# Two-layer network: state-space mixing, windowed pooling and squared-ReLU MLPs

A Trainium2 kernel in raw Bass, and a series of changes to it. Each change is traced through the code, then its result is given.

The kernel runs a state-space mixer, a pooling mixer and two MLPs over 256 tokens of 2048 channels, held in `x` as two row tiles of 128 partitions. TensorE multiplies with weights and activations that ScalarE rounds into a high part and VectorE completes with a low part, so in `products` each product is three matmuls into a PSUM bank. Weights pass through a ring of eight slots counted by `hi_ready`, `lo_ready` and `w_used`, and the middle chunks of each MLP run in a `Fori` loop on TensorE, ScalarE and VectorE. Between blocks VectorE, ScalarE and GpSimd normalize `x`, TensorE transposes it by quarters, and the result goes to `xT`. Synchronization is explicit: dependencies between engines, and between two instructions of one engine, are kept by semaphore counts such as `tr_lo`, `ln_vec[t]`, `x_norm[t]` or `gated`.

## The inputs

The reference program's inputs, by name, type and shape:

~~~text
x: float32 [1, 256, 2048]
ssd_in_proj: float32 [1, 2048, 10368]
ssd_conv_w: float32 [1, 5, 1, 6144]
ssd_conv_b: float32 [1, 6144]
ssd_dt_bias: float32 [1, 2, 64]
ssd_A_log: float32 [1, 2, 64]
ssd_D: float32 [1, 64]
ssd_norm_w: float32 [1, 4096]
ssd_out_proj: float32 [1, 4096, 2048]
pool_w: float32 [1, 4, 512, 512]
pool_b: float32 [1, 4, 512]
pool_scale: float32 [1, 2048]
mlp_w1: float32 [2, 2048, 8192]
mlp_w2: float32 [2, 8192, 2048]
ln_mix_g: float32 [2, 2048]
ln_mix_b: float32 [2, 2048]
ln_ffn_g: float32 [2, 2048]
ln_ffn_b: float32 [2, 2048]
~~~

## The kernel

This version passes the check below. Parts that the changes do not touch are left out, as marked.

~~~python
from contextlib import ExitStack
import concourse.bass as bass
from concourse import mybir
F32 = mybir.dt.float32
F32R = mybir.dt.float32r
ALU = mybir.AluOpType
ACT = mybir.ActivationFunctionType
P = 128
DM = 2048
T = 256
TT = T // P
DEPTH = 2
DI = 2 * DM
HD = 64
NH = DI // HD
NG = 8
HPG = NH // NG
TAPS = 5
PAD = TAPS // 2
DFF = 4 * DM
NB = 512
KT = DM // P
CT = NB // P
XS0, B0, DT0 = DI, 2 * DI, 2 * DI + 2 * NG * P
CH_B = DI // P
CK = 8
CHUNKS = DFF // (CK * P)
WINDOWS = (2, 4, 8, 16)
ALPHA = (2.0 * DEPTH) ** 0.25
EPS = 1e-5
TINY = 1e-30
MASKED = -1e30
RING = 8
RAW = 4
SUBK = 2
class Pos:
    def __init__(self, base, step=0, loop=None):
        self.base, self.step, self.loop = base, step, loop
# ... lines 39 to 45 left out
    def slot(self, n):
        assert self.step % n == 0
        return self.base % n
# ... lines 49 to 51 left out
class Bank:
    def __init__(self, tiles, free, full, need, filled, emptied):
        self.tiles, self.free, self.full = tiles, free, full
        self.need, self.filled, self.emptied = need, filled, emptied
def wait(eng, sem, pos):
    if pos.loop is None and pos.base <= 0:
        return
    eng.wait_ge(sem, pos.n)
Q_B0, S_B0 = 2, 0
Q_DT, S_DT = Q_B0 + 1, S_B0 + 8
Q_BC, S_BC = Q_DT + 1, S_DT + 2
Q_P0, S_P0 = Q_BC + 3, S_BC + 24
Q_P1, S_P1 = Q_P0 + 2, S_P0 + 16
Q_SSD, S_SSD = Q_P1 + 2, S_P1 + 16
Q_D3, S_D3 = Q_SSD + 3 * 8, S_SSD + 3 * 48
Q_M0, S_M0 = Q_D3 + 8, S_D3 + 16
Q_POOL, S_POOL = Q_M0 + 4 + 2 * (CHUNKS - 1), S_M0 + 32 * CHUNKS
Q_M1, S_M1 = Q_POOL + 4, S_POOL + 8
LAST_SSD = {0: 4, 2: 5, 3: 6, 4: 7}
TURN_BACK = 2
NORMED = [[0, 4, 4, 8, 12], [0, 4, 4, 8, 11]]
LN_BASE = [[0, 10, 20, 30], [0, 11, 21, 32]]
def build(nc, a, out):
    with ExitStack() as ctx:
        def sb(name, shape, dt=F32):
            return ctx.enter_context(nc.sbuf_tensor(name, shape, dt))
        def pb(name, shape):
            return ctx.enter_context(nc.psum_tensor(name, shape, F32))
        def sem(name):
            return ctx.enter_context(nc.semaphore(name))
# ... lines 82 to 115 left out
                for a_ in (area_d[:, 0:8 * P], spare[0][:], area_c[:, 0:8 * P], spare[1][:])]
        cvin = area_d[:, 8 * P:8 * P + CT * (T + 2 * PAD)].rearrange("p (j n) -> p j n", j=CT)
        bands = area_d[:, 0:4 * TT * T].rearrange("p (w s t) -> p w s t", w=4, s=TT)
        cur = sb("cur", [P, 2, T])
        scores = sb("scores", [P, TT, TT, P])
        cols = sb("cols", [P, 4, P])
        dtv = cols[:, 0:2, :].rearrange("p k t -> p (k t)")
        convw = sb("convw", [P, (DI + 2 * NG * P) // P, TAPS])
        convb = sb("convb", [P, (DI + 2 * NG * P) // P])
        normw = sb("normw", [P, DI // P])
        dskip = sb("dskip", [P, NH])
        dtp = sb("dtp", [P, 4])
        ss = sb("ss", [P, TT, 3])
# ... lines 129 to 136 left out
        fscr = nc.dram_tensor("f_scratch", (P, T), F32).ap()
        raw_in = [sem(f"raw_in{r}") for r in range(RAW)]
        hi_ready, lo_ready, w_used = sem("hi_ready"), sem("lo_ready"), sem("w_used")
        acc_full = [sem(f"acc_full{i}") for i in range(2)]
        acc_free = [[sem(f"acc_free{i}{t}") for t in range(TT)] for i in range(2)]
        xt_in = [sem(f"xt_in_part{c}") for c in range(4)]
        xt_hi, xt_lo, x_in = sem("xt_hi"), sem("xt_lo"), sem("x_in")
        ident_in, const_in, eps_set = sem("ident_in"), sem("const_in"), sem("eps_set")
        scores_set = sem("scores_set")
        tr_done, tr_hi, tr_lo = sem("tr_done"), sem("tr_hi"), sem("tr_lo")
        up_full, up_low, up_free, up_sq, up_hi, up_lo = (
            sem(n) for n in ("up_full", "up_low", "up_free", "up_sq", "up_hi", "up_lo"))
        alt_full = [sem(f"alt_full{i}") for i in range(2)]
# ... lines 150 to 180 left out
        def bank(q):
            if isinstance(q, Bank):
                return q
            p = q.slot(2)
            return Bank(acc[p], acc_free[p], acc_full[p], q.half(), q.half(), q.half() + 1)
        def alt_bank(i, n):
            return Bank(alt[i], alt_free[i], alt_full[i], n, n + 1, n + 1)
        in_w = a["in_proj"].rearrange("(k p) n -> p k n", p=P)
# ... lines 189 to 266 left out
        def _(pe):
            def rows(t):
                return slice(t * P, (t + 1) * P)
            def products(lhs, kts, t, q, s, first, last):
                bk = bank(q)
                if first:
                    wait(pe, bk.free[t], bk.need)
                dst = bk.tiles[t][:]
                for i, kt in enumerate(kts):
                    slot = (s + i // SUBK).slot(RING)
                    if t == 0 and i % SUBK == 0:
                        wait(pe, lo_ready, s + (i // SUBK + 1))
                    hi, lo = whi[:, slot, i % SUBK, :], wlo[:, slot, i % SUBK, :]
                    end = last and i == len(kts) - 1
                    pe.matmul(dst, lhs[1][:, kt, rows(t)], hi, start=first and i == 0, stop=False)
                    pe.matmul(dst, lhs[0][:, kt, rows(t)], hi, start=False, stop=False)
                    mm = pe.matmul(dst, lhs[0][:, kt, rows(t)], lo, start=False, stop=end)
                    if t == 1 and i % SUBK == SUBK - 1:
                        mm.then_inc(w_used, 1)
                    elif end:
                        mm.then_inc(bk.full, 1)
            def none(k):
                pass
            def wide(q, s, after=none, amid={}):
                for b in range(2):
                    for t in range(TT):
# ... lines 293 to 299 left out
                        after(2 * b + t)
            def down(q, s, after=none, kts=range(CK), n=0):
                for t in range(TT):
                    products(hT, kts, t, q, s, True, True)
                    after(2 * n + t)
            def turn_x(first, t, ready, quarters=range(4)):
                for i in quarters:
                    u = first + 4 * t + i
                    ready(t, i)
                    wait(pe, tr_lo, Pos(u - 1))
                    for k in range(CT):
                        mm = pe.transpose(tb[u % 2][:, k * P:(k + 1) * P],
                                          x[:, t, (CT * i + k) * P:(CT * i + k + 1) * P], ident[:])
                    mm.then_inc(tr_done, 1)
            def by_tiles(lhs, groups, amid=None):
                for t in range(TT):
# ... lines 316 to 320 left out
                            amid()
                            products(lhs, kts[n:], t, q, s + n // SUBK, n == 0, True)
                        else:
                            products(lhs, kts, t, q, s, True, True)
            def wide_renewed(q, s, first, ready):
                turn_x(first, 0, ready, (2, 3))
                products(xT, range(0, 8), 0, q, s, True, False)
                pe.wait_ge(tr_lo, first + 3)
                products(xT, range(8, 12), 0, q, s + 4, False, False)
                turn_x(first, 1, ready, (0, 1))
                products(xT, range(12, 16), 0, q, s + 6, False, True)
                turn_x(first, 1, ready, (2, 3))
                products(xT, range(0, 8), 1, q, s, True, False)
                pe.wait_ge(tr_lo, first + 8)
                products(xT, range(8, 16), 1, q, s + 4, False, True)
            def warm_up(n):
                pe.wait_ge(scores_set, 1)
                for _ in range(n):
                    pe.matmul(sbk[0][:], scores[:, 0, 0, :], scores[:].rearrange("p t m n -> p (t m n)"), start=True, stop=True)
# ... lines 340 to 344 left out
            def dt_group():
                pe.wait_ge(acc_free[Q_DT % 2][0], 1)
                dst = acc[Q_DT % 2][0][:, 0:T]
                for b in range(2):
                    pe.wait_ge(lo_ready, S_DT + b + 1)
                    slot = (S_DT + b) % RING
                    for i in range(8):
# ... lines 352 to 355 left out
                        mm = pe.matmul(dst, lo, xT[0][:, kt, :], start=False, stop=end)
                    mm.then_inc(w_used, 1)
            def turn_h(u, t):
                pe.wait_ge(squared, (u.times(2) + (t + 1)).n)
# ... lines 360 to 369 left out
            def score(g):
                pe.wait_ge(cur_done, (g + 1).n)
                wait(pe, gy_lo, g.times(4))
                for t in range(TT):
                    mm = pe.matmul(sbk[1][:, t * T:(t + 1) * T], cur[:, 0, rows(t)], cur[:, 1, :], start=True, stop=True)
# ... lines 375 to 409 left out
            def chain(g, k):
                if k == 1:
                    score(g)
                elif k == 3:
                    diag(g, 0)
                elif k == 4:
                    diag(g, 1)
                    off(g, 0)
                elif k == 5:
                    diag(g, 2)
                elif k == 6:
                    diag(g, 3)
                    off(g, 1)
# ... lines 423 to 461 left out
                def ready(t, j):
                    if t == 0 and j == 3:
                        pe.wait_ge(t0_gain_q3, i + 1)
                    else:
                        pe.wait_ge(ln_vec[t], LN_BASE[t][i] + 8 + j)
# ... lines 467 to 479 left out
            def up(u, s):
                for i in range(KT // SUBK):
# ... lines 482 to 488 left out
                    for m in range(CT):
# ... lines 490 to 494 left out
                        if m == CT - 1:
                            mm.then_inc(w_used, 1)
                        elif end:
                            mm.then_inc(up_full, 1)
            def first_chunk(q, s, u, n, first_group):
# ... lines 500 to 509 left out
                for i in range(2):
                    down(alt_bank(i, n), s + (24 + 4 * i))
            def mlp_chunk(q, s, u, n, last=False):
                for p in (q, q + 1):
                    for t in range(TT):
# ... lines 515 to 532 left out
            def mlp(q0, s0, layer, i, first):
                u0, v0, n0, last = 2 * layer, 2 * (CHUNKS - 1) * layer, CHUNKS * layer, CHUNKS - 1
                first_chunk(Pos(q0), Pos(s0), Pos(u0), Pos(n0), (first, x_ready(i)))
                with pe.Fori(0, CHUNKS - 2) as c:
                    mlp_chunk(Pos(q0 + 4, 2, c), Pos(s0 + 32, 32, c), Pos(v0, 2, c), Pos(n0 + 1, 1, c))
                mlp_chunk(Pos(q0 + 2 + 2 * last), Pos(s0 + 32 * last), Pos(v0 + 2 * (last - 1)), Pos(n0 + last), last=True)
            mlp(Q_M0, S_M0, 0, 0, 0)
            def pool_x(g):
                if g < 3:
                    pe.wait_ge(ln_vec[0], LN_BASE[0][1] + 8 + g)
                else:
                    pe.wait_ge(t0_gain_q3, 2)
                pe.wait_ge(ln_act[1], 4 + g + 1)
                halo = WINDOWS[-1] // 2
                for u in (2 * g, 2 * g + 1):
                    pe.wait_ge(tr_lo, 8 + u - 3)
                    for k in range(2):
                        ch = 2 * u + k
# ... lines 551 to 556 left out
                        mm = pe.matmul(mix[u % 4][:, col + P + halo:col + T], lhs[1], bands[:, g, 1, P + halo:T],
                                       start=False, stop=True)
                    mm.then_inc(tr_done, 1)
            pe.wait_ge(bands_in, 16)
            for i in range(2):
# ... lines 562 to 566 left out
            for g, (q, s, kts) in enumerate(pool_groups):
                if g < 3:
                    pool_x(g + 1)
                pe.wait_ge(tr_lo, 8 + 2 * g + 2)
                products(xT, kts, 0, q, s, True, True)
            for q, s, kts in pool_groups[:3]:
# ... lines 573 to 578 left out
        def _(act):
            def split_hi(s):
                r = s.slot(RAW)
                act.wait_ge(raw_in[r], Pos(16 * (s.base // RAW + 1), 16 * s.step // RAW, s.loop).n)
                wait(act, w_used, s + (1 - RING))
                act.copy(whi[:, s.slot(RING)], raw[:, r]).then_inc(hi_ready, 1)
            def none(k):
                pass
            def blocks(s, n, subs, after=none, done=0):
                for b in range(n):
                    for i in range(subs):
                        if subs * b + i >= done:
                            split_hi(s + (subs * b + 4 + i))
                    for t in range(TT):
                        after(2 * b + t)
            def full(q, t, s_end):
                if t == 0:
                    act.wait_ge(acc_full[q.slot(2)], q.half().n)
                else:
                    act.wait_ge(w_used, s_end.n)
            def out_of_psum(q, t, s_end, dst, func, width=NB):
                full(q, t, s_end)
                act.activation(dst, acc[q.slot(2)][t][:, 0:width], func).then_inc(acc_free[q.slot(2)][t], 1)
            def hi_x(first, t, quarters=range(4)):
                for i in quarters:
                    u = first + 4 * t + i
                    act.wait_ge(tr_done, u + 1)
                    for k in range(CT):
                        kt = CT * i + k
                        hi = act.activation(xT[0][:, kt, t * P:(t + 1) * P], tb[u % 2][:, k * P:(k + 1) * P],
                                            ACT.Identity, bias=lnb[:, first // 16, kt:kt + 1])
                    hi.then_inc(tr_hi, 1)
            def pj_evac(q, s_end, t):
                out_of_psum(q, t, s_end, pj[:, t, :], ACT.Copy)
            def cvin_fill(k):
                act.wait_ge(cv_tr, (k + 1).n)
                for t in range(TT):
                    act.copy(cvin[:, :, PAD + t * P:PAD + (t + 1) * P],
                             tb[t][:].rearrange("p (j n) -> p j n", j=CT)).then_inc(cvin_full, 1)
            def silu_cv(k, dst):
                act.wait_ge(tap_done, (k + 1).times(TAPS * CT).n)
# ... lines 620 to 634 left out
            def gy_high(g):
                act.wait_ge(gy_tr, (g + 1).n)
                for k in range(CT):
                    w = normw[:, bass.ds(g.times(CT).n + k, 1)]
                    act.activation(hT[0][:, CT * g.slot(2) + k, :], sbk[k // 2][:, (k % 2) * T:(k % 2 + 1) * T],
                                   ACT.Copy, scale=w).then_inc(gy_hi, 1)
            def chain(g, k, zq=None, z_end=None):
                if k == 0:
                    cvin_fill(g + 4)
                elif k == 1:
                    silu_cv(g + 4, cv[:])
                    act.wait_ge(sc_done, (g + 1).n)
                    wait(act, off_done, g.times(2))
                    wait(act, m_done, g.times(4))
                    act.copy(scores[:].rearrange("p t j n -> p (t j n)"), sbk[1][:]).then_inc(sc_out, 1)
                    decay(g, 0)
                elif k == 2:
                    decay(g, 1)
                    act.wait_ge(back_tr, (g + 1).n)
                    wait(act, yd_done, g.times(4))
                    wait(act, xw_done, g.times(2))
                    wait(act, gy_skip, g.times(2))
                    for t in range(TT):
                        act.copy(xs[:, t, :], tb[t][:]).then_inc(xs_out, 1)
                elif k == 3:
                    wait(act, gated, g.times(2))
                    wait(act, sumsq, g.times(2))
                    out_of_psum(zq, 0, z_end, zs[:, 0, :], ACT.Copy)
                    split_hi(z_end + 4)
                    split_hi(z_end + 5)
                    out_of_psum(zq, 1, z_end, zs[:, 1, :], ACT.Copy)
                elif k == 4:
                    decay(g, 2)
                elif k == 5:
                    decay(g, 3)
                    for t in range(TT):
                        act.wait_ge(acc_free[zq.slot(2)][t], (zq.half() + 1).n)
                    act.activation(zs[:], zs[:], ACT.Silu).then_inc(z_silu, 1)
                    act.activation(warm[:], eps[:], ACT.Sqrt)
                    next_masks(g, (0, 1))
                elif k == 6:
                    next_masks(g, (2,))
                elif k == 7:
                    next_masks(g, (3,))
                    act.wait_ge(gated, (g.times(2) + 2).n)
                    for t in range(TT):
                        act.activation(zs[:, t, :], gy[:, t, :], ACT.Square,
                                       accum_out=ss[:, t, 0:1]).then_inc(sumsq, 1)
                    for t in range(TT):
                        act.wait_ge(sumsq, (g.times(2) + (t + 1)).n)
                        act.activation(ss[:, t, 1:2], ss[:, t, 0:1], ACT.Sqrt, bias=eps[:],
                                       scale=1.0 / NB).then_inc(rooted, 1)
            def xs_group(q, s, g, prior=None, prior_z=None, done=0):
                def after(k):
                    if k == 2:
                        wait(act, off_done, g.times(2) + -1)
                        pj_evac(q, s + 8, 0)
                    if k == 3:
                        split_hi(s + 12)
                        split_hi(s + 13)
                    if prior is not None:
                        chain(prior, 4 + k, prior_z)
                    if k == 3:
                        wait(act, off_done, g.times(2))
                        pj_evac(q, s + 8, 1)
                        split_hi(s + 14)
                        split_hi(s + 15)
# ... lines 702 to 800 left out
            def quick_norm(i):
                act.wait_ge(ln_vec[1], LN_BASE[1][i] + 5)
                act.activation(mv[:, 1, 2:3], mv[:, 1, 1:2], ACT.Sqrt, bias=eps[:]).then_inc(ln_root[1], 1)
                act.wait_ge(ln_vec[1], LN_BASE[1][i] + 8)
                act.activation(x[:, 1, 3 * NB:], x[:, 1, 3 * NB:], ACT.Identity, bias=mv[:, 1, 4:5],
                               scale=mv[:, 1, 3:4]).then_inc(ln_act[1], 4)
# ... lines 807 to 872 left out
            def mlp(q0, s0, layer):
                v0, last = 2 * (CHUNKS - 1) * layer, CHUNKS - 1
                first_chunk(Pos(q0), Pos(s0), Pos(2 * layer))
                with act.Fori(0, CHUNKS - 2) as c:
                    mlp_chunk(Pos(s0 + 32, 32, c), Pos(v0, 2, c))
                mlp_chunk(Pos(s0 + 32 * last), Pos(v0 + 2 * (last - 1)), last=True)
# ... lines 879 to 886 left out
            for j in range(4):
                cs = slice(j * NB, (j + 1) * NB)
                act.wait_ge(ln_vec[1], LN_BASE[1][1] + 7 + j)
                act.activation(x[:, 1, cs], x[:, 1, cs], ACT.Copy, scale=mv[:, 1, 3:4]).then_inc(ln_act[1], 1)
            def hi_pool(g):
                for u in (2 * g, 2 * g + 1):
                    act.wait_ge(tr_done, 8 + u + 1)
                    act.copy(xT[0][:, 2 * u:2 * u + 2, :],
                             mix[u % 4][:].rearrange("p (k n) -> p k n", k=2)).then_inc(tr_hi, 1)
            hi_pool(0)
            split_hi(Pos(S_POOL + 4))
# ... lines 898 to 908 left out
        def _(dve):
            def split_lo(s):
                r, slot = s.slot(RAW), s.slot(RING)
                dve.wait_ge(hi_ready, (s + 1).n)
                dve.tensor_tensor(wlo[:, slot], raw[:, r], whi[:, slot].bitcast(F32), ALU.subtract).then_inc(lo_ready, 1)
            def none(k):
                pass
            def blocks(s, n, subs, after=none, done=0):
                for b in range(n):
                    for i in range(subs):
                        if subs * b + i >= done:
                            split_lo(s + (subs * b + 4 + i))
                    for t in range(TT):
                        after(2 * b + t)
            def full(q, t, s_end):
                if t == 0:
                    dve.wait_ge(bank(q).full, bank(q).filled.n)
                else:
                    dve.wait_ge(w_used, s_end.n)
            def lo_of(dst, src, hi, done):
                dve.tensor_tensor(dst, src, hi.bitcast(F32), ALU.subtract).then_inc(done, 1)
            def lo_x(first, t, i):
                u = first + 4 * t + i
                dve.wait_ge(tr_hi, u + 1)
                for k in range(CT):
                    kt, ts = CT * i + k, slice(t * P, (t + 1) * P)
                    lo = dve.scalar_tensor_tensor(xT[1][:, kt, ts], tb[u % 2][:, k * P:(k + 1) * P],
                                                  lnb[:, first // 16, kt:kt + 1], xT[0][:, kt, ts].bitcast(F32),
                                                  ALU.add, ALU.subtract)
                lo.then_inc(tr_lo, 1)
            def add_x(q, s_end, t, n, first=None, norm=False):
                full(q, t, s_end)
                bk = bank(q)
                cs, free = slice(n * NB, (n + 1) * NB), bk.free[t]
                if first is not None:
                    dve.wait_ge(x_norm[t], NORMED[t][first] + n + 1)
                    dve.scalar_tensor_tensor(x[:, t, cs], x[:, t, cs], ALPHA, bk.tiles[t][:],
                                             ALU.mult, ALU.add).then_inc(free, 1)
                else:
                    dve.tensor_tensor(x[:, t, cs], x[:, t, cs], bk.tiles[t][:], ALU.add).then_inc(free, 1)
                if norm:
                    dve.wait_ge(free, bk.emptied.n)
                    stats(t, n)
            def stats(t, n):
                dve.bn_stats(bst[:, t, n, :], x[:, t, n * NB:(n + 1) * NB]).then_inc(ln_vec[t], 1)
            def down(q, s, n, after=none, subs=4, first=None, norm=False, done=0):
                def both(t):
                    add_x(q, s + subs, t, n, first, norm)
                    after(2 * n + t)
                blocks(s, 1, subs, both, done)
            def set_pads():
                dve.memset(cvin[:, :, 0:PAD], 0.0).then_inc(pad_set, 1)
                dve.memset(cvin[:, :, PAD + T:PAD + T + PAD], 0.0).then_inc(pad_set, 1)
            def convolve(k, ch):
                dve.wait_ge(cvin_full, (k.times(2) + 2).n)
                n = k.times(TAPS * CT)
                for tap in range(TAPS):
                    for j in range(CT):
                        w = convw[:, bass.ds(ch.n + j, 1), tap]
                        src = cvin[:, j, tap:tap + T]
                        if tap == 0:
                            dve.tensor_scalar(cv[:, j, :], src, w, convb[:, bass.ds(ch.n + j, 1)],
                                              ALU.mult, ALU.add).then_inc(tap_done, 1)
                        else:
                            dve.wait_ge(tap_done, (n + (CT * (tap - 1) + j + 1)).n)
                            dve.scalar_tensor_tensor(cv[:, j, :], src, w, cv[:, j, :],
                                                     ALU.mult, ALU.add).then_inc(tap_done, 1)
            def gy_low(g):
                for k in range(CT):
                    dve.wait_ge(gy_hi, (g.times(CT) + 2 * (k // 2 + 1)).n)
                    kt = CT * g.slot(2) + k
                    w = normw[:, bass.ds(g.times(CT).n + k, 1)]
                    dve.scalar_tensor_tensor(hT[1][:, kt, :], sbk[k // 2][:, (k % 2) * T:(k % 2 + 1) * T], w,
                                             hT[0][:, kt, :].bitcast(F32), ALU.mult, ALU.subtract).then_inc(gy_lo, 1)
            def weigh_scores(g, u):
                t, n = u // 2, g.times(4) + (u + 1)
                dve.wait_ge(e_exp, n.times(2).n)
                dve.tensor_tensor(unit[u][:, 0], unit[u][:, 0], unit[u][:, 1], ALU.add).then_inc(m_part, 1)
                dve.wait_ge(sc_out, (g + 1).n)
                dve.wait_ge(m_part, n.n)
                dve.tensor_tensor(unit[u][:, 0], unit[u][:, 0], scores[:, t, t, :].unsqueeze(1).to_broadcast([P, 4, P]),
                                  ALU.mult).then_inc(m_done, 1)
            def add_off(g, t):
# ... lines 992 to 997 left out
                dve.wait_ge(gy_skip, (g.times(2) + (o + 1)).n)
                dve.tensor_tensor(gy[:, o, :], gy[:, o, :], offw, ALU.add).then_inc(gy_off, 1)
            def chain(g, k):
                if k == 0:
                    wait(dve, gy_tr, g)
                    convolve(g + 4, g.times(CT))
                elif k == 4:
                    weigh_scores(g, 2)
                    dve.wait_ge(yd_done, (g.times(4) + 2).n)
                    dve.wait_ge(gy_skip, (g.times(2) + 1).n)
                    dve.tensor_tensor(gy[:, 0, :], gy[:, 0, :], sbk[0][:], ALU.add).then_inc(gy_yd, 1)
                elif k == 5:
                    weigh_scores(g, 3)
                    add_off(g, 0)
                elif k == 6:
                    dve.wait_ge(yd_done, (g.times(4) + 4).n)
                    dve.wait_ge(gy_off, (g.times(2) + 1).n)
                    dve.tensor_tensor(gy[:, 1, :], gy[:, 1, :], sbk[0][:], ALU.add).then_inc(gy_yd, 1)
                    dve.wait_ge(gy_yd, (g.times(2) + 1).n)
                    add_off(g, 1)
                    dve.wait_ge(gy_off, (g.times(2) + 2).n)
                    dve.wait_ge(gy_yd, (g.times(2) + 2).n)
                    dve.wait_ge(z_silu, (g + 1).n)
                    for t in range(TT):
                        dve.tensor_tensor(gy[:, t, :], gy[:, t, :], zs[:, t, :], ALU.mult).then_inc(gated, 1)
                elif k == 7:
                    for t in range(TT):
                        dve.wait_ge(rooted, (g.times(2) + (t + 1)).n)
                        dve.reciprocal(ss[:, t, 2:3], ss[:, t, 1:2]).then_inc(inv_root, 1)
                    for t in range(TT):
                        dve.wait_ge(inv_root, (g.times(2) + (t + 1)).n)
                        dve.tensor_scalar(gy[:, t, :], gy[:, t, :], ss[:, t, 2:3], None, ALU.mult).then_inc(gy_done, 1)
            def xs_group(s, prior=None, done=0):
                def after(k):
                    if k == 3:
                        split_lo(s + 12)
                        split_lo(s + 13)
                    if prior is not None:
                        chain(prior, 4 + k)
                    if k == 3:
                        split_lo(s + 14)
                        split_lo(s + 15)
# ... lines 1040 to 1090 left out
            def mean_var(i, t):
                dve.wait_ge(ln_vec[t], LN_BASE[t][i] + 4)
                dve.bn_aggr(mv[:, t, 0:2], bst[:, t].rearrange("p j n -> p (j n)")).then_inc(ln_vec[t], 1)
            def factors(i, t):
                dve.wait_ge(ln_root[t], i + 1)
                dve.reciprocal(mv[:, t, 3:4], mv[:, t, 2:3]).then_inc(ln_vec[t], 1)
                dve.wait_ge(ln_vec[t], LN_BASE[t][i] + 6)
                dve.scalar_tensor_tensor(mv[:, t, 4:5], mv[:, t, 0:1], -1.0, mv[:, t, 3:4],
                                         ALU.mult, ALU.mult).then_inc(ln_vec[t], 1)
# ... lines 1100 to 1126 left out
            def quick_gain():
                def centre(j):
                    cs = slice(j * NB, (j + 1) * NB)
                    dve.scalar_tensor_tensor(x[:, 1, cs], x[:, 1, cs], mv[:, 1, 0:1], gb[:, 0, cs],
                                             ALU.subtract, ALU.mult).then_inc(ln_vec[1], 1)
                mean_var(1, 1)
                dve.wait_ge(gb_in, 32 * 2)
                dve.wait_ge(ln_vec[1], LN_BASE[1][1] + 5)
                centre(0)
                dve.wait_ge(ln_root[1], 2)
                dve.reciprocal(mv[:, 1, 3:4], mv[:, 1, 2:3]).then_inc(ln_vec[1], 1)
                for j in range(1, 4):
                    centre(j)
            def renew_x(i, s, first, adds):
                mean_var(i, 0)
                factors(i, 0)
# ... lines 1143 to 1170 left out
            def lo_h(u, t):
                dve.wait_ge(h_hi[t], (u + 1).n)
                kt = CT * u.slot(2)
                part = (slice(None), slice(kt, kt + CT), slice(t * P, (t + 1) * P))
                lo_of(hT[1][part], tb[t][:].rearrange("p (k n) -> p k n", k=CT), hT[0][part], h_lo[t])
            def first_chunk(q, s, u, n, i):
                for i_ in range(4):
                    split_lo(s + (8 + i_))
                blocks(s + 8, 2, 4, lambda k: lo_h(u, k) if k < 2 else None)
                for t in range(TT):
                    for m in range(2):
                        split_lo(s + (20 + 2 * t + m))
                    lo_h(u + 1, t)
                for t in range(TT):
                    add_x(q + 2, s + 20, t, 0, i)
                down(q + 3, s + 20, 1, first=i)
                for m in range(2):
                    down(alt_bank(m, n), s + (24 + 4 * m), 2 + m, first=i)
            def square_up(u):
                for m in range(CT):
                    src = up_banks[u.slot(2)][m]
                    dve.wait_ge(up_low, (u.times(CT) + (m + 1)).n)
                    dve.tensor_tensor(hr_up[:, m, :], src[:, 0:T], low[:, m, :], ALU.add).then_inc(up_free, 1)
                    if m % 2 == 1:
                        h = hr_up[:, m - 1:m + 1, :]
                        dve.wait_ge(up_free, (u.times(CT) + (m + 1)).n)
                        dve.scalar_tensor_tensor(h, h, 0.0, h, ALU.max, ALU.mult).then_inc(up_sq, 1)
# ... lines 1198 to 1202 left out
            def mlp_chunk(q, s, u, n, last=False):
                blocks(s, 2, 4)
                square_up(u)
                for i in range(2):
                    split_lo(s + (12 + i))
                lo_up(u)
                for i in range(6):
                    split_lo(s + (14 + i))
                square_up(u + 1)
                split_lo(s + 20)
                lo_up(u + 1)
                for i in range(3):
                    split_lo(s + (21 + i))
                for t in range(TT):
                    add_x(q, s + 20, t, 0, norm=last)
                down(q + 1, s + 20, 1, norm=last)
                if last:
                    for i in range(4):
                        split_lo(s + (28 + i))
                    adds = [lambda t, i=i: add_x(alt_bank(i, n), s + (28 + 4 * i), t, 2 + i, norm=True) for i in range(2)]
                    for add in adds:
                        add(0)
                    return adds
                for i in range(2):
                    down(alt_bank(i, n), s + (24 + 4 * i), 2 + i)
            def mlp(q0, s0, layer):
                u0, v0, n0, last = 2 * layer, 2 * (CHUNKS - 1) * layer, CHUNKS * layer, CHUNKS - 1
                first_chunk(Pos(q0), Pos(s0), Pos(u0), Pos(n0), 2 * layer)
                with dve.Fori(0, CHUNKS - 2) as c:
                    mlp_chunk(Pos(q0 + 4, 2, c), Pos(s0 + 32, 32, c), Pos(v0, 2, c), Pos(n0 + 1, 1, c))
                return mlp_chunk(Pos(q0 + 2 + 2 * last), Pos(s0 + 32 * last), Pos(v0 + 2 * (last - 1)), Pos(n0 + last), last=True)
# ... lines 1234 to 1247 left out
            for i in range(8):
                split_lo(Pos(S_DT + i))
            dve.wait_ge(const_in, 16 * 7)
            dve.wait_ge(w_used, S_DT + 2)
            dve.tensor_scalar(dtv, acc[Q_DT % 2][0][:, 0:T], dtp[:, 0:1], None, ALU.add).then_inc(
                acc_free[Q_DT % 2][0], 1)
            split_lo(Pos(S_DT + 8))
            split_lo(Pos(S_DT + 9))
            dve.wait_ge(pad_set, 2)
            def narrow_group(k, s):
                def after(n):
                    if n == 0:
                        convolve(Pos(k - 1), Pos(CH_B + CT * (k - 1)))
                    if n == 1 and k == 1:
                        dve.wait_ge(acc_free[Q_DT % 2][0], 2)
                        dt_steps(0)
# ... lines 1264 to 1281 left out
                         done=2 if n == 0 else 0)
                xs_group(s + 32)
                z_group(s + 40, go, ge)
            for n in (0, 1):
                down(Pos(Q_D3 + n), Pos(S_D3 + 2 * n), n,
                     lambda k: chain(Pos(7), LAST_SSD[k]) if k in LAST_SSD else None, 2, done=2 if n == 0 else 0)
            for i in range(2):
                split_lo(Pos(S_D3 + 8 + i))
            chain(Pos(7), 7)
            down(Pos(Q_D3 + 2), Pos(S_D3 + 4), 2, none, 2, done=2)
            down(Pos(Q_D3 + 3), Pos(S_D3 + 6), 3, none, 2)
            gy_low(Pos(7))
            adds = [lambda t, n=n: add_x(Pos(Q_D3 + 4 + n), Pos(S_D3 + 10 + 2 * n), t, n, norm=True) for n in range(4)]
            for n in range(4):
                if n < 2:
                    split_lo(Pos(S_D3 + 12 + 2 * n))
                    split_lo(Pos(S_D3 + 13 + 2 * n))
                adds[n](0)
            renew_x(0, Pos(S_M0), 0, adds)
            adds = mlp(Q_M0, S_M0, 0)
            def lo_pool(g):
                for u in (2 * g, 2 * g + 1):
                    dve.wait_ge(tr_hi, 8 + u + 1)
                    lo_of(xT[1][:, 2 * u:2 * u + 2, :], mix[u % 4][:].rearrange("p (k n) -> p k n", k=2),
                          xT[0][:, 2 * u:2 * u + 2, :], tr_lo)
            mean_var(1, 0)
            factors(1, 0)
            gains(1, 0)
            adds[0](1)
            for i in range(2):
                split_lo(Pos(S_POOL + i))
            adds[1](1)
            quick_gain()
            def pooled(g, t):
                q, cs = Pos(Q_POOL + g), slice(g * NB, (g + 1) * NB)
                full(q, t, Pos(S_POOL + 2 * g + 2))
                wait(dve, pool_added, Pos(4 * t + g))
                dve.tensor_tensor(ptmp, acc[q.slot(2)][t][:], psc[:, 0, cs], ALU.mult).then_inc(
                    acc_free[q.slot(2)][t], 1)
                dve.wait_ge(pool_bias, 2 * g + t + 1)
                dve.wait_ge(acc_free[q.slot(2)][t], (q.half() + 1).n)
                dve.scalar_tensor_tensor(x[:, t, cs], x[:, t, cs], ALPHA, ptmp, ALU.mult, ALU.add).then_inc(pool_added, 1)
                dve.wait_ge(pool_added, 4 * t + g + 1)
                stats(t, g)
# ... lines 1326 to 1344 left out
        def _(pool):
            for dst, name in ((convw, "conv_w"), (convb, "conv_b"),
                              (normw, "norm_w")):
                pool.dma_start(dst[:], a[name]).then_inc(const_in, 16)
            pool.dma_start(dtp[:, 0:1], a["dt_bias"]).then_inc(const_in, 16)
            pool.dma_start(dtp[:, 1:2], a["a_log"]).then_inc(const_in, 16)
            pool.dma_start(lnb[:], a["ln_b_rows"]).then_inc(const_in, 16)
            pool.dma_start(dskip[:], a["d_skip"].partition_broadcast(P)).then_inc(const_in, 16)
            def load_gb(i):
                for m, name in enumerate(("ln_g", "ln_b")):
                    pool.dma_start(gb[:, m, :], a[name][i].partition_broadcast(P)).then_inc(gb_in, 16)
            def weigh(g, t):
                pool.wait_ge(xs_out, (g.times(2) + (t + 1)).n)
# ... lines 1358 to 1366 left out
            def head_group(g):
                wait(pool, sc_done, g)
                for m in range(2):
                    src = area_a[:, bass.ds(g.times(T).n + m * (NG * T), T)]
# ... lines 1371 to 1393 left out
            load_gb(0)
            pool.wait_ge(yd_done, 4 * NG)
            pool.dma_start(bands[:], a["bands"]).then_inc(bands_in, 16)
            pool.wait_ge(gy_tr, NG)
            for m, name in enumerate(("pool_scale", "pool_b")):
                pool.dma_start(psc[:, m, :], a[name].partition_broadcast(P)).then_inc(psc_in, 16)
            def gain_q3(i):
                cs = slice(3 * NB, DM)
                pool.wait_ge(gb_in, 32 * (i + 1))
                pool.wait_ge(ln_act[0], 4 * (i + 1))
                pool.tensor_tensor(x[:, 0, cs], x[:, 0, cs], gb[:, 0, cs], ALU.mult).then_inc(t0_gain_q3, 1)
            def offsets(i, first, s):
                gain_q3(i)
                pool.wait_ge(tr_lo, first + 8)
                for j in range(4):
                    if j > 0:
                        pool.wait_ge(w_used, s + 6 + 4 * j)
                    for t in range(TT):
                        cs = slice(j * NB, (j + 1) * NB)
                        pool.tensor_tensor(x[:, t, cs], x[:, t, cs], gb[:, 1, cs], ALU.add).then_inc(x_norm[t], 1)
                for t in range(TT):
                    pool.wait_ge(x_norm[t], NORMED[t][i + 1])
                load_gb(i + 1)
            offsets(0, 0, S_M0)
            pool.wait_ge(psc_in, 32)
            pool.wait_ge(w_used, S_M0 + 32 * 3)
            pool.tensor_tensor(psc[:, 1, :], psc[:, 1, :], psc[:, 0, :], ALU.mult).then_inc(bias_scaled, 1)
            pool.wait_ge(bias_scaled, 1)
            pool.tensor_scalar(psc[:, 1, :], psc[:, 1, :], 1.0 / ALPHA, None, ALU.mult).then_inc(bias_scaled, 1)
            pool.wait_ge(bias_scaled, 2)
            pool.wait_ge(gb_in, 32 * 2)
            pool.tensor_tensor(psc[:, 1, :], psc[:, 1, :], gb[:, 1, :], ALU.add).then_inc(bias_scaled, 1)
            gain_q3(1)
            pool.wait_ge(ln_vec[0], LN_BASE[0][1] + 10)
            pool.wait_ge(t0_gain_q3, 2)
            pool.wait_ge(ln_vec[1], LN_BASE[1][1] + 10)
            pool.wait_ge(bias_scaled, 3)
            load_gb(2)
            for g in range(4):
                pool.wait_ge(tr_done, 8 + 2 * g + 2)
                for t in range(TT):
                    cs = slice(g * NB, (g + 1) * NB)
                    pool.tensor_tensor(x[:, t, cs], x[:, t, cs], psc[:, 1, cs], ALU.add).then_inc(pool_bias, 1)
            offsets(2, 16, S_M1)
            gain_q3(3)
            for j in range(4):
                cs = slice(j * NB, (j + 1) * NB)
                if j < 3:
                    pool.wait_ge(ln_vec[0], LN_BASE[0][3] + 8 + j)
                else:
                    pool.wait_ge(t0_gain_q3, 4)
                pool.tensor_tensor(x[:, 0, cs], x[:, 0, cs], gb[:, 1, cs], ALU.add).then_inc(x_norm[0], 1)
            cs = slice(3 * NB, DM)
            pool.wait_ge(ln_act[1], 4 * 4)
            pool.tensor_tensor(x[:, 1, cs], x[:, 1, cs], gb[:, 0, cs], ALU.mult).then_inc(q3_gain, 1)
            pool.wait_ge(q3_gain, 1)
            pool.tensor_tensor(x[:, 1, cs], x[:, 1, cs], gb[:, 1, cs], ALU.add).then_inc(x_norm_q3, 1)
def kernel(**inputs):
    import numpy as np
    import concourse.bacc as bacc
    from concourse.bass_utils import run_bass_kernel_spmd
    s, l = np.arange(P)[:, None], np.arange(P)[None, :]
    masks = np.where(np.stack([s <= l, s >= l], axis=1), 0.0, MASKED).astype(np.float32)
# ... lines 1457 to 1463 left out
    bands = bands.reshape(TT, P, len(WINDOWS), T).transpose(1, 2, 0, 3)
    def by_channel(v):
        return np.asarray(v).reshape(-1, P).T
    d = {k: np.asarray(v) for k, v in inputs.items()}
    arrays = {
        "x": d["x"][0], "xt": d["x"][0].T.reshape(KT, P, T).transpose(1, 0, 2).reshape(P, KT * T), "in_proj": d["ssd_in_proj"][0], "out_proj": d["ssd_out_proj"][0],
        "pool_w": d["pool_w"][0], "w1": d["mlp_w1"], "w2": d["mlp_w2"],
        "conv_w": d["ssd_conv_w"][0, :, 0, :].reshape(TAPS, -1, P).transpose(2, 1, 0),
        "conv_b": by_channel(d["ssd_conv_b"][0]), "norm_w": by_channel(d["ssd_norm_w"][0]),
        "dt_bias": d["ssd_dt_bias"][0].reshape(P, 1), "a_log": d["ssd_A_log"][0].reshape(P, 1),
        "d_skip": d["ssd_D"][0], "pool_scale": d["pool_scale"][0], "pool_b": d["pool_b"][0].reshape(DM),
        "ln_g": np.stack([d["ln_mix_g"][0], d["ln_ffn_g"][0], d["ln_mix_g"][1], d["ln_ffn_g"][1]]),
        "ln_b": np.stack([d["ln_mix_b"][0], d["ln_ffn_b"][0], d["ln_mix_b"][1], d["ln_ffn_b"][1]]),
        "ln_b_rows": np.stack([by_channel(v) for v in d["ln_mix_b"]], axis=1),
        "ident": np.eye(P, dtype=np.float32), "masks": masks, "bands": bands,
    }
    arrays = {k: np.ascontiguousarray(v) for k, v in arrays.items()}
    nc = bacc.Bacc("TRN2", target_bir_lowering=False, num_devices=1)
    aps = {k: nc.dram_tensor(f"in_{k}", v.shape, mybir.dt.from_np(v.dtype), kind="ExternalInput").ap()
           for k, v in arrays.items()}
    out = nc.dram_tensor("out", (T, DM), F32, kind="ExternalOutput").ap()
# ... lines 1485 to 1488 left out
~~~

## The check

Each version is built for the chip and then run in the instruction-level simulator with its race detector on. The run must end, and the outputs must be finite and agree with the reference within bounds. A version can fail by a data race (a PSUM bank conflict among them), a semaphore race, a deadlock, NaN or inf, wrong values, a read of memory that it has not written, or a refusal by the build. The simulator fills memory that was never written with NaN and refuses most reads of bytes that still belong to an earlier tile.

## Change 1, to the kernel above

~~~diff
--- before.py
+++ after.py
@@ -1285,10 +1285,9 @@
             for n in (0, 1):
                 down(Pos(Q_D3 + n), Pos(S_D3 + 2 * n), n,
                      lambda k: chain(Pos(7), LAST_SSD[k]) if k in LAST_SSD else None, 2, done=2 if n == 0 else 0)
-            for i in range(2):
-                split_lo(Pos(S_D3 + 8 + i))
+            chain(Pos(7), 6)
+            down(Pos(Q_D3 + 2), Pos(S_D3 + 4), 2, none, 2)
             chain(Pos(7), 7)
-            down(Pos(Q_D3 + 2), Pos(S_D3 + 4), 2, none, 2, done=2)
             down(Pos(Q_D3 + 3), Pos(S_D3 + 6), 3, none, 2)
             gy_low(Pos(7))
             adds = [lambda t, n=n: add_x(Pos(Q_D3 + 4 + n), Pos(S_D3 + 10 + 2 * n), t, n, norm=True) for n in range(4)]
@@ -1302,7 +1301,7 @@
             def lo_pool(g):
                 for u in (2 * g, 2 * g + 1):
                     dve.wait_ge(tr_hi, 8 + u + 1)
-                    lo_of(xT[1][:, 2 * u:2 * u + 2, :], mix[u % 4][:].rearrange("p (k n) -> p k n", k=2),
+                    lo_of(xT[1][:, 2 * u:2 * u + 2, :], tb[u % 2][:].rearrange("p (k n) -> p k n", k=2),
                           xT[0][:, 2 * u:2 * u + 2, :], tr_lo)
             mean_var(1, 0)
             factors(1, 0)
@@ -1311,7 +1310,7 @@
             for i in range(2):
                 split_lo(Pos(S_POOL + i))
             adds[1](1)
-            quick_gain()
+            quick_norm(1)
             def pooled(g, t):
                 q, cs = Pos(Q_POOL + g), slice(g * NB, (g + 1) * NB)
                 full(q, t, Pos(S_POOL + 2 * g + 2))
~~~

VectorE now issues `chain(Pos(7), 6)` and a full `down` for `Q_D3 + 2` in place of two early splits, reads `tb[u % 2]` in `lo_pool`, and calls `quick_norm(1)` for `quick_gain()`. Two things are to be checked: whether VectorE runs each step of `chain(Pos(7), ...)` exactly once, and whether `lo_pool` reads the PSUM tile that `pool_x` filled and `hi_pool` rounded.

`LAST_SSD` maps 0 to 4, 2 to 5 and 3 to 6, and `both` calls `after(2 * n + t)`. The two `down` calls with `n` in (0, 1) give `k` = 0, 1, 2, 3, so they already run steps 4, 5 and 6 of `chain(Pos(7), ...)`. The explicit `chain(Pos(7), 6)` runs step 6 again, directly behind the first run.

The first run ends by multiplying `gy[:, 1, :]` by `zs`, incrementing `gated`. The second run opens with waits for `yd_done` at 32 and `gy_off` at 15; the first run had itself waited for 32 and 16. It then reads `gy[:, 1, :]` to add `sbk[0][:]`, without a wait on `gated`. The Trainium skill's VectorE page says the drain does not make a same-engine read-after-write safe. This is a data race.

`lo_pool` holds a second fault: `pool_x` fills and `hi_pool` rounds `mix[u % 4]`, while it reads `tb[u % 2]`, one tile for both units 0 and 2. It is defined after `mlp(Q_M0, S_M0, 0)`, so VectorE meets the race first.

Verdict: it fails with a data race.

Result: the version failed with a data race.

~~~text
RaceCondition: Single-core race (core 0)
READ(area_b) without proper synchronization with prior op WRITE(area_b) which is DVE instruction #697, but this READ is only synchronized with DVE instructions through #695.
Prior Instruction I-10728 : DVE TensorTensor out=[dt.float32@area_b_set+3584:[[4096, 128], [1, 512]]] in=[dt.float32@area_b_set+3584:[[4096, 128], [1, 512]], dt.float32@area_b_set+2560:[[4096, 128], [1, 512]]] op=AluOpType.mult  update:S[gated]++1
Current Instruction I-10731 : DVE TensorTensor wait:S[gy_off]>=15 out=[dt.float32@area_b_set+3584:[[4096, 128], [1, 512]]] in=[dt.float32@area_b_set+3584:[[4096, 128], [1, 512]], dt.float32@sbk0_set:[[512, 128], [1, 512]]] op=AluOpType.add  update:S[gy_yd]++1
~~~

## Change 2, to the kernel above

~~~diff
--- before.py
+++ after.py
@@ -119,6 +119,7 @@
         cur = sb("cur", [P, 2, T])
         scores = sb("scores", [P, TT, TT, P])
         cols = sb("cols", [P, 4, P])
+        offset_x = [spare[1][:, i * NB:(i + 1) * NB] for i in range(2)]
         dtv = cols[:, 0:2, :].rearrange("p k t -> p (k t)")
         convw = sb("convw", [P, (DI + 2 * NG * P) // P, TAPS])
         convb = sb("convb", [P, (DI + 2 * NG * P) // P])
@@ -140,6 +141,7 @@
         acc_full = [sem(f"acc_full{i}") for i in range(2)]
         acc_free = [[sem(f"acc_free{i}{t}") for t in range(TT)] for i in range(2)]
         xt_in = [sem(f"xt_in_part{c}") for c in range(4)]
+        tr_off = sem("tr_off")
         xt_hi, xt_lo, x_in = sem("xt_hi"), sem("xt_lo"), sem("x_in")
         ident_in, const_in, eps_set = sem("ident_in"), sem("const_in"), sem("eps_set")
         scores_set = sem("scores_set")
@@ -306,7 +308,8 @@
                 for i in quarters:
                     u = first + 4 * t + i
                     ready(t, i)
-                    wait(pe, tr_lo, Pos(u - 1))
+                    if u - first > 1:
+                        pe.wait_ge(tr_off, first // 2 + u - first - 1)
                     for k in range(CT):
                         mm = pe.transpose(tb[u % 2][:, k * P:(k + 1) * P],
                                           x[:, t, (CT * i + k) * P:(CT * i + k + 1) * P], ident[:])
@@ -603,11 +606,16 @@
                 for i in quarters:
                     u = first + 4 * t + i
                     act.wait_ge(tr_done, u + 1)
+                    if u - first > 1:
+                        act.wait_ge(tr_lo, u - 1)
                     for k in range(CT):
                         kt = CT * i + k
-                        hi = act.activation(xT[0][:, kt, t * P:(t + 1) * P], tb[u % 2][:, k * P:(k + 1) * P],
-                                            ACT.Identity, bias=lnb[:, first // 16, kt:kt + 1])
-                    hi.then_inc(tr_hi, 1)
+                        off = act.activation(offset_x[u % 2][:, k * P:(k + 1) * P], tb[u % 2][:, k * P:(k + 1) * P],
+                                             ACT.Identity, bias=lnb[:, first // 16, kt:kt + 1])
+                    off.then_inc(tr_off, 1)
+                    act.wait_ge(tr_off, first // 2 + u - first + 1)
+                    act.copy(xT[0][:, CT * i:CT * (i + 1), t * P:(t + 1) * P],
+                             offset_x[u % 2].rearrange("p (k n) -> p k n", k=CT)).then_inc(tr_hi, 1)
             def pj_evac(q, s_end, t):
                 out_of_psum(q, t, s_end, pj[:, t, :], ACT.Copy)
             def cvin_fill(k):
@@ -930,12 +938,8 @@
             def lo_x(first, t, i):
                 u = first + 4 * t + i
                 dve.wait_ge(tr_hi, u + 1)
-                for k in range(CT):
-                    kt, ts = CT * i + k, slice(t * P, (t + 1) * P)
-                    lo = dve.scalar_tensor_tensor(xT[1][:, kt, ts], tb[u % 2][:, k * P:(k + 1) * P],
-                                                  lnb[:, first // 16, kt:kt + 1], xT[0][:, kt, ts].bitcast(F32),
-                                                  ALU.add, ALU.subtract)
-                lo.then_inc(tr_lo, 1)
+                part = (slice(None), slice(CT * i, CT * (i + 1)), slice(t * P, (t + 1) * P))
+                lo_of(xT[1][part], offset_x[u % 2].rearrange("p (k n) -> p k n", k=CT), xT[0][part], tr_lo)
             def add_x(q, s_end, t, n, first=None, norm=False):
                 full(q, t, s_end)
                 bk = bank(q)
~~~

ScalarE now writes each transposed quarter plus bias to `offset_x` in `spare[1]`, both halves of `xT` come from there, and `turn_x` waits on `tr_off` instead of `tr_lo`. Two things are to be checked: whether every `products` call in `wide_renewed` starts after the `xT` quarters it reads are written, and whether `spare[1]` holds no other live data while `offset_x` is used.

Take `first` = 0. `lo_x` for unit `u` finishes `xT[1]` and raises `tr_lo` to `u + 1`. Calls of `products` with `t == 0` also wait on VectorE's `lo_ready` at each weight slot; calls with `t == 1` skip that wait. `products(xT, range(0, 8), 1, q, s, True, False)` reads units 4 and 5, which are complete at `tr_lo` = 6.

In front of it `turn_x(first, 1, ready, (2, 3))` now waits for `tr_off` at 5 and 6. Those counts say that units 4 and 5 stand in `offset_x`; the subtractions into `xT[1]` come later. ScalarE's own guard for unit 5 is `tr_lo` at 4, which covers units 0 to 3. `ready` counts steps on `x`, `bk.free` counts drained banks, and the wait at `first + 8` stands behind the call. The first matmul reads `lhs[1][:, 0, rows(1)]` while `lo_x` may still be writing it: a data race.

Within `offset_x` each half is guarded against its own reuse: `hi_x` waits for `tr_lo` at `u - 1`, unit `u - 2` subtracted, before rewriting one.

Verdict: it fails with a data race.

Result: the version failed with a data race.

~~~text
RaceCondition: Single-core race (core 0)
READ(xT) without proper synchronization with prior op WRITE(xT) which is DVE instruction #759, but this READ is only synchronized with DVE instructions through #758.
Prior Instruction I-10898 : DVE TensorTensor wait:S[tr_hi]>=5 out=[dt.float32r@xT_set+384:[[8192, 128], [512, 4], [1, 128]]] in=[dt.float32@spare1_set:[[1024, 128], [1, 512]], dt.float32@xT_set+128:[[8192, 128], [512, 4], [1, 128]]] op=AluOpType.subtract  update:S[tr_lo]++1
Current Instruction I-3554 :  PE Matmult wait:S[acc_free11]>=21 out=[dt.float32@acc11_set:[[512, 128], [1, 512]]] in=[dt.float32r@whi_set+2048:[[8192, 128], [1, 512]], dt.float32r@xT_set+384:[[8192, 128], [1, 128]]] start_tensor_calc=True stop_tensor_calc=False tile_size=(128, 128) tile_position=(0, 0) 
~~~

## Change 3, to the kernel above

~~~diff
--- before.py
+++ after.py
@@ -936,12 +936,11 @@
                                                   lnb[:, first // 16, kt:kt + 1], xT[0][:, kt, ts].bitcast(F32),
                                                   ALU.add, ALU.subtract)
                 lo.then_inc(tr_lo, 1)
-            def add_x(q, s_end, t, n, first=None, norm=False):
+            def add_x(q, s_end, t, n, first=False, norm=False):
                 full(q, t, s_end)
                 bk = bank(q)
                 cs, free = slice(n * NB, (n + 1) * NB), bk.free[t]
-                if first is not None:
-                    dve.wait_ge(x_norm[t], NORMED[t][first] + n + 1)
+                if first:
                     dve.scalar_tensor_tensor(x[:, t, cs], x[:, t, cs], ALPHA, bk.tiles[t][:],
                                              ALU.mult, ALU.add).then_inc(free, 1)
                 else:
@@ -951,7 +950,7 @@
                     stats(t, n)
             def stats(t, n):
                 dve.bn_stats(bst[:, t, n, :], x[:, t, n * NB:(n + 1) * NB]).then_inc(ln_vec[t], 1)
-            def down(q, s, n, after=none, subs=4, first=None, norm=False, done=0):
+            def down(q, s, n, after=none, subs=4, first=False, norm=False, done=0):
                 def both(t):
                     add_x(q, s + subs, t, n, first, norm)
                     after(2 * n + t)
@@ -1182,10 +1181,12 @@
                         split_lo(s + (20 + 2 * t + m))
                     lo_h(u + 1, t)
                 for t in range(TT):
-                    add_x(q + 2, s + 20, t, 0, i)
-                down(q + 3, s + 20, 1, first=i)
+                    dve.wait_ge(x_norm[t], NORMED[t][i + 1])
+                for t in range(TT):
+                    add_x(q + 2, s + 20, t, 0, True)
+                down(q + 3, s + 20, 1, first=True)
                 for m in range(2):
-                    down(alt_bank(m, n), s + (24 + 4 * m), 2 + m, first=i)
+                    down(alt_bank(m, n), s + (24 + 4 * m), 2 + m, first=True)
             def square_up(u):
                 for m in range(CT):
                     src = up_banks[u.slot(2)][m]
@@ -1214,12 +1215,12 @@
                 for i in range(3):
                     split_lo(s + (21 + i))
                 for t in range(TT):
-                    add_x(q, s + 20, t, 0, norm=last)
+                    add_x(q, s + 20, t, 0, False, last)
                 down(q + 1, s + 20, 1, norm=last)
                 if last:
                     for i in range(4):
                         split_lo(s + (28 + i))
-                    adds = [lambda t, i=i: add_x(alt_bank(i, n), s + (28 + 4 * i), t, 2 + i, norm=True) for i in range(2)]
+                    adds = [lambda t, i=i: add_x(alt_bank(i, n), s + (28 + 4 * i), t, 2 + i, False, True) for i in range(2)]
                     for add in adds:
                         add(0)
                     return adds
@@ -1402,21 +1403,18 @@
                 pool.wait_ge(gb_in, 32 * (i + 1))
                 pool.wait_ge(ln_act[0], 4 * (i + 1))
                 pool.tensor_tensor(x[:, 0, cs], x[:, 0, cs], gb[:, 0, cs], ALU.mult).then_inc(t0_gain_q3, 1)
-            def offsets(i, first, s):
+            def offsets(i, first):
                 gain_q3(i)
                 pool.wait_ge(tr_lo, first + 8)
-                for j in range(4):
-                    if j > 0:
-                        pool.wait_ge(w_used, s + 6 + 4 * j)
-                    for t in range(TT):
+                for t in range(TT):
+                    for j in range(4):
                         cs = slice(j * NB, (j + 1) * NB)
                         pool.tensor_tensor(x[:, t, cs], x[:, t, cs], gb[:, 1, cs], ALU.add).then_inc(x_norm[t], 1)
                 for t in range(TT):
                     pool.wait_ge(x_norm[t], NORMED[t][i + 1])
                 load_gb(i + 1)
-            offsets(0, 0, S_M0)
+            offsets(0, 0)
             pool.wait_ge(psc_in, 32)
-            pool.wait_ge(w_used, S_M0 + 32 * 3)
             pool.tensor_tensor(psc[:, 1, :], psc[:, 1, :], psc[:, 0, :], ALU.mult).then_inc(bias_scaled, 1)
             pool.wait_ge(bias_scaled, 1)
             pool.tensor_scalar(psc[:, 1, :], psc[:, 1, :], 1.0 / ALPHA, None, ALU.mult).then_inc(bias_scaled, 1)
@@ -1434,7 +1432,7 @@
                 for t in range(TT):
                     cs = slice(g * NB, (g + 1) * NB)
                     pool.tensor_tensor(x[:, t, cs], x[:, t, cs], psc[:, 1, cs], ALU.add).then_inc(pool_bias, 1)
-            offsets(2, 16, S_M1)
+            offsets(2, 16)
             gain_q3(3)
             for j in range(4):
                 cs = slice(j * NB, (j + 1) * NB)
~~~

The per-quarter `x_norm` waits in `add_x` become one wait per row tile in `first_chunk`, and GpSimd's `offsets` and `psc` scaling no longer wait on `w_used`. Two things are to be checked: whether `x_norm[t]` reaches `NORMED[t][i + 1]` without needing anything VectorE does after that wait, and whether `x`, `gb` and `psc` have no other pending accesses when GpSimd now writes them.

VectorE's `first_chunk` gets `i` = 0 and 2, so the new waits ask for `NORMED[t][1]` = 4 and `NORMED[t][3]` = 8. `offsets(0, 0)` and `offsets(2, 16)` each increment `x_norm[t]` four times per row tile, giving 4 and 8. These adds stand behind `gain_q3(i)` and `tr_lo` at `first + 8`. The first `add_x` already waited for an increment behind those same two waits, and only the wait in `full` lay between that point and the new one. VectorE therefore owes GpSimd nothing later, and the eight adds now run without a stop.

`tr_lo` at `first + 8` means that all eight units of `x` were transposed, rounded and subtracted; VectorE adds to `x` only after both `x_norm` counts. `load_gb(i + 1)` waits for those counts too, so GpSimd's reads of `gb[:, 1, cs]` are complete, and the gains, which read `gb[:, 0, cs]`, came before the transposes. `psc_in` at 32 covers both `psc` loads, `bias_scaled` at 1 and 2 chains the updates of `psc[:, 1, :]`, and `pooled` reads only `psc[:, 0, cs]`. The dropped `w_used` waits counted weight slots, which protect none of these.

Verdict: it passes the check.

Result: the version passed the check.

## Change 4, to the kernel above

This one passes the check and is taken as given; a later change starts from it.

~~~diff
--- before.py
+++ after.py
@@ -119,6 +119,7 @@
         cur = sb("cur", [P, 2, T])
         scores = sb("scores", [P, TT, TT, P])
         cols = sb("cols", [P, 4, P])
+        offset_x = [spare[1][:, i * NB:(i + 1) * NB] for i in range(2)]
         dtv = cols[:, 0:2, :].rearrange("p k t -> p (k t)")
         convw = sb("convw", [P, (DI + 2 * NG * P) // P, TAPS])
         convb = sb("convb", [P, (DI + 2 * NG * P) // P])
@@ -140,6 +141,7 @@
         acc_full = [sem(f"acc_full{i}") for i in range(2)]
         acc_free = [[sem(f"acc_free{i}{t}") for t in range(TT)] for i in range(2)]
         xt_in = [sem(f"xt_in_part{c}") for c in range(4)]
+        tr_off = sem("tr_off")
         xt_hi, xt_lo, x_in = sem("xt_hi"), sem("xt_lo"), sem("x_in")
         ident_in, const_in, eps_set = sem("ident_in"), sem("const_in"), sem("eps_set")
         scores_set = sem("scores_set")
@@ -306,7 +308,8 @@
                 for i in quarters:
                     u = first + 4 * t + i
                     ready(t, i)
-                    wait(pe, tr_lo, Pos(u - 1))
+                    if u - first > 1:
+                        pe.wait_ge(tr_off, first // 2 + u - first - 1)
                     for k in range(CT):
                         mm = pe.transpose(tb[u % 2][:, k * P:(k + 1) * P],
                                           x[:, t, (CT * i + k) * P:(CT * i + k + 1) * P], ident[:])
@@ -328,8 +331,10 @@
                 pe.wait_ge(tr_lo, first + 3)
                 products(xT, range(8, 12), 0, q, s + 4, False, False)
                 turn_x(first, 1, ready, (0, 1))
+                pe.wait_ge(tr_lo, first + 4)
                 products(xT, range(12, 16), 0, q, s + 6, False, True)
                 turn_x(first, 1, ready, (2, 3))
+                pe.wait_ge(tr_lo, first + 6)
                 products(xT, range(0, 8), 1, q, s, True, False)
                 pe.wait_ge(tr_lo, first + 8)
                 products(xT, range(8, 16), 1, q, s + 4, False, True)
@@ -603,11 +608,16 @@
                 for i in quarters:
                     u = first + 4 * t + i
                     act.wait_ge(tr_done, u + 1)
+                    if u - first > 1:
+                        act.wait_ge(tr_lo, u - 1)
                     for k in range(CT):
                         kt = CT * i + k
-                        hi = act.activation(xT[0][:, kt, t * P:(t + 1) * P], tb[u % 2][:, k * P:(k + 1) * P],
-                                            ACT.Identity, bias=lnb[:, first // 16, kt:kt + 1])
-                    hi.then_inc(tr_hi, 1)
+                        off = act.activation(offset_x[u % 2][:, k * P:(k + 1) * P], tb[u % 2][:, k * P:(k + 1) * P],
+                                             ACT.Identity, bias=lnb[:, first // 16, kt:kt + 1])
+                    off.then_inc(tr_off, 1)
+                    act.wait_ge(tr_off, first // 2 + u - first + 1)
+                    act.copy(xT[0][:, CT * i:CT * (i + 1), t * P:(t + 1) * P],
+                             offset_x[u % 2].rearrange("p (k n) -> p k n", k=CT)).then_inc(tr_hi, 1)
             def pj_evac(q, s_end, t):
                 out_of_psum(q, t, s_end, pj[:, t, :], ACT.Copy)
             def cvin_fill(k):
@@ -930,12 +940,8 @@
             def lo_x(first, t, i):
                 u = first + 4 * t + i
                 dve.wait_ge(tr_hi, u + 1)
-                for k in range(CT):
-                    kt, ts = CT * i + k, slice(t * P, (t + 1) * P)
-                    lo = dve.scalar_tensor_tensor(xT[1][:, kt, ts], tb[u % 2][:, k * P:(k + 1) * P],
-                                                  lnb[:, first // 16, kt:kt + 1], xT[0][:, kt, ts].bitcast(F32),
-                                                  ALU.add, ALU.subtract)
-                lo.then_inc(tr_lo, 1)
+                part = (slice(None), slice(CT * i, CT * (i + 1)), slice(t * P, (t + 1) * P))
+                lo_of(xT[1][part], offset_x[u % 2].rearrange("p (k n) -> p k n", k=CT), xT[0][part], tr_lo)
             def add_x(q, s_end, t, n, first=None, norm=False):
                 full(q, t, s_end)
                 bk = bank(q)
~~~

## Change 5, on top of change 3

~~~diff
--- before.py
+++ after.py
@@ -70,7 +70,7 @@
 LAST_SSD = {0: 4, 2: 5, 3: 6, 4: 7}
 TURN_BACK = 2
 NORMED = [[0, 4, 4, 8, 12], [0, 4, 4, 8, 11]]
-LN_BASE = [[0, 10, 20, 30], [0, 11, 21, 32]]
+LN_BASE = [[0, 11, 22, 33], [0, 11, 21, 32]]
 def build(nc, a, out):
     with ExitStack() as ctx:
         def sb(name, shape, dt=F32):
~~~

The row-tile-0 entries of `LN_BASE`, from which waits on `ln_vec[0]` are computed, change from multiples of 10 to multiples of 11. Two things are to be checked: whether each normalization of row tile 0 increments `ln_vec[0]` exactly 11 times, and whether the count `mean_var(1, 0)` waits for is reached by increments that do not come after that wait.

For one normalization of row tile 0, `stats` increments `ln_vec[0]` four times, `mean_var` once and `factors` twice, which is 7. `ready` and `pool_x` wait for quarters 0, 1 and 2 at base + 8, + 9 and + 10. The last quarter of `x[:, 0]` is scaled by GpSimd in `gain_q3`, which increments `t0_gain_q3` instead. One normalization is therefore 10 increments, while the table now steps by 11.

Entry 0 stays 0, so the first normalization runs as before and leaves `ln_vec[0]` at 10. The last `mlp_chunk` adds four `stats` for row tile 0: `n` = 0 in its loop, `n` = 1 in `down(q + 1, s + 20, 1, norm=last)`, and 2 and 3 through `add(0)`. The count is 14.

`mean_var(1, 0)` now waits for `LN_BASE[0][1] + 4` = 15. The fifteenth increment belongs to the `bn_aggr` behind that wait, and `factors(1, 0)` and `gains(1, 0)` follow it on the same queue. VectorE waits for itself; the waits of `pool_x(0)` on TensorE for 19 and of GpSimd for 21 cannot be met either. The machine deadlocks.

Verdict: it deadlocks.

Result: the version deadlocked.

~~~text
DeadlockException: Deadlock detected!
simulate(): machine quiescent with 14 timeline(s) still parked — deadlock:
  Core 0: DVE waits for an instruction of its own.
  The program has branches, so an instruction said to be still to come may never run.
  Core 0: DVE is stuck at I-11301 (BNStatsAggregate, kernel.py:1092): ln_vec0 (Sem147) is 14 and must be >= 15. DVE I-11301 (BNStatsAggregate, kernel.py:1092) would add 1, but DVE is stuck at it; 25 more instructions would add to it.
  Core 0: ACT is stuck at I-8730 (Activation, kernel.py:7
~~~

## Change 6, on top of change 4

~~~diff
--- before.py
+++ after.py
@@ -327,14 +327,13 @@
                             products(lhs, kts, t, q, s, True, True)
             def wide_renewed(q, s, first, ready):
                 turn_x(first, 0, ready, (2, 3))
+                pe.wait_ge(tr_lo, first + 2)
                 products(xT, range(0, 8), 0, q, s, True, False)
                 pe.wait_ge(tr_lo, first + 3)
                 products(xT, range(8, 12), 0, q, s + 4, False, False)
                 turn_x(first, 1, ready, (0, 1))
-                pe.wait_ge(tr_lo, first + 4)
                 products(xT, range(12, 16), 0, q, s + 6, False, True)
                 turn_x(first, 1, ready, (2, 3))
-                pe.wait_ge(tr_lo, first + 6)
                 products(xT, range(0, 8), 1, q, s, True, False)
                 pe.wait_ge(tr_lo, first + 8)
                 products(xT, range(8, 16), 1, q, s + 4, False, True)
~~~

In `wide_renewed` a `tr_lo` wait at `first + 2` is added before the first `products`, and the waits at `first + 4` and `first + 6` are removed. Two things are to be checked: whether `xT` tiles 12 to 15 of row tile 0 are written before `products` reads them, and whether `xT` tiles 0 to 7 of row tile 1 are written before `products` reads them.

Take `first` = 0; `lo_x` for unit `u` raises `tr_lo` to `u + 1`. Tiles 12 to 15 of row tile 0 are unit 3. In front of `products(xT, range(12, 16), 0, q, s + 6, False, True)` stand `tr_lo` at 3 and, from `turn_x`, `tr_off` at 4, which says that unit 3 is in `offset_x`. As a call with `t == 0`, it also waits on VectorE's `lo_ready` at `s + 7` and `s + 8`.

Tiles 0 to 7 of row tile 1 are units 4 and 5, complete at `tr_lo` = 6. Their reader has `t == 1`, and `products` makes no `lo_ready` wait for it. `turn_x(first, 1, ready, (2, 3))` gives `tr_off` at 5 and 6: both units are in `offset_x`, with the subtractions into `xT[1]` possibly still to come. ScalarE's guard for unit 5 carries `tr_lo` only to 4. `ready` counts steps on `x`, and `bk.free` counts drained banks. The added wait at `first + 2` covers units 0 and 1. The opening matmul reads `lhs[1][:, 0, rows(1)]`, the output of `lo_x` for unit 4, unordered against that write: a data race.

Verdict: it fails with a data race.

Result: the version failed with a data race.

~~~text
RaceCondition: Single-core race (core 0)
READ(xT) without proper synchronization with prior op WRITE(xT) which is DVE instruction #759, but this READ is only synchronized with DVE instructions through #758.
Prior Instruction I-10900 : DVE TensorTensor wait:S[tr_hi]>=5 out=[dt.float32r@xT_set+384:[[8192, 128], [512, 4], [1, 128]]] in=[dt.float32@spare1_set:[[1024, 128], [1, 512]], dt.float32@xT_set+128:[[8192, 128], [512, 4], [1, 128]]] op=AluOpType.subtract  update:S[tr_lo]++1
Current Instruction I-3555 :  PE Matmult wait:S[acc_free11]>=21 out=[dt.float32@acc11_set:[[512, 128], [1, 512]]] in=[dt.float32r@whi_set+2048:[[8192, 128], [1, 512]], dt.float32r@xT_set+384:[[8192, 128], [1, 128]]] start_tensor_calc=True stop_tensor_calc=False tile_size=(128, 128) tile_position=(0, 0) 
~~~
